# A change to a kernel

A Trainium2 kernel in raw Bass. Each change is traced through the code before it is run; then its result is given, and at the end why.

## The inputs

From the reference program:

~~~python
D_MODEL = 1024
BATCH = 1
SEQ = 1024
DEPTH = 1
N_META = 16
HEAD_DIM = 64
CONF_HEADS = 8
SC_HEADS = 8
CONF_W = CONF_HEADS * HEAD_DIM
SC_W = SC_HEADS * HEAD_DIM
MIX_W = CONF_W + SC_W
PROJ_W = 2 * CONF_W + 3 * SC_W
CONF_KERNEL = 31
SC_KERNEL = 3
N_GROUPS = 4
EXPERTS_PER_GROUP = 8
N_EXPERTS = N_GROUPS * EXPERTS_PER_GROUP
TOP_K_EXPERT = 2
D_EXPERT = 512
MOE_BLOCK = 256
EPS = 1e-6
kernel_name = "hymba_conformer_shortconv_hier_moe"
_drawn_inputs = setup_inputs
def setup_inputs(seed: int = 0) -> dict:
    key = jax.random.key(seed)
    ks = jax.random.split(key, 20)
    f32 = jnp.float32
    nrm = lambda k, shape, scale: jax.random.normal(k, shape, f32) * scale
    return {
        "x": nrm(ks[0], (BATCH, SEQ, D_MODEL), 1.0),
        "meta_tokens": nrm(ks[1], (N_META, D_MODEL), 1.0),
        "norm_mix_g": 1.0 + nrm(ks[2], (DEPTH, D_MODEL), 0.02),
        "w_in": nrm(ks[3], (DEPTH, D_MODEL, PROJ_W), D_MODEL ** -0.5),
        "conf_dw_w": nrm(ks[4], (DEPTH, CONF_KERNEL, CONF_W), CONF_KERNEL ** -0.5),
        "conf_dw_b": nrm(ks[5], (DEPTH, CONF_W), 0.02),
        "conf_ln_g": 1.0 + nrm(ks[6], (DEPTH, CONF_W), 0.02),
        "conf_ln_b": nrm(ks[7], (DEPTH, CONF_W), 0.02),
        "sc_conv_w": nrm(ks[8], (DEPTH, SC_KERNEL, SC_W), SC_KERNEL ** -0.5),
        "w_out": nrm(ks[9], (DEPTH, MIX_W, D_MODEL), MIX_W ** -0.5),
        "norm_ffn_g": 1.0 + nrm(ks[10], (DEPTH, D_MODEL), 0.02),
        "w_router_group": nrm(ks[11], (DEPTH, D_MODEL, N_GROUPS), D_MODEL ** -0.5),
        "b_router_group": nrm(ks[12], (DEPTH, N_GROUPS), 0.01),
        "w_router_expert": nrm(ks[13], (DEPTH, D_MODEL, N_EXPERTS), D_MODEL ** -0.5),
        "b_router_expert": nrm(ks[14], (DEPTH, N_EXPERTS), 0.01),
        "w_exp_gate": nrm(ks[15], (DEPTH, N_EXPERTS, D_MODEL, D_EXPERT), D_MODEL ** -0.5),
        "w_exp_up": nrm(ks[16], (DEPTH, N_EXPERTS, D_MODEL, D_EXPERT), D_MODEL ** -0.5),
        "w_exp_down": nrm(ks[17], (DEPTH, N_EXPERTS, D_EXPERT, D_MODEL), D_EXPERT ** -0.5),
        "final_norm_g": 1.0 + nrm(ks[18], (D_MODEL,), 0.02),
    }
def setup_inputs(seed=0):
    import zlib
    import numpy as np
    out = dict(_drawn_inputs(seed))
    spreads = {}
    factors = {'conf_ln_g': 3.148,
     'conf_ln_b': 3.46,
     'norm_ffn_g': 2.668,
     'b_router_group': 5.206,
     'b_router_expert': 5.513,
     'final_norm_g': 2.913}
    for name, (base, spread) in spreads.items():
        noise = np.random.default_rng([zlib.crc32(name.encode()), seed]).standard_normal(out[name].shape)
        drawn = base * np.exp(spread * noise) if base else spread * noise
        out[name] = __import__('jax').numpy.asarray(drawn.astype(out[name].dtype))
    for name, factor in factors.items():
        out[name] = (out[name] * factor).astype(out[name].dtype)
    return out
~~~

## The kernel

This version passes the check below. Parts that the changes do not touch are left out, as marked.

~~~python
import concourse.bass as bass
from concourse import mybir
from concourse.alu_op_type import AluOpType as ALU
ACT = mybir.ActivationFunctionType
AX = mybir.AxisListType
F32 = mybir.dt.float32
F32R = mybir.dt.float32r
I32 = mybir.dt.int32
U32 = mybir.dt.uint32
P = 128
D = 1024
KD = D // P
META = 16
SEQ = 1024
NT = SEQ // P
# ... lines 16 to 18 left out
TAPS, STAPS = 31, 3
# ... lines 20 to 26 left out
NG, NEG = 4, 8
NE = NG * NEG
NL = NG + NE
# ... lines 30 to 35 stand in the diff
EPS = 1e-6
OOB = 4096
class Tally:
    def __init__(self, eng, sem):
        self.eng, self.sem, self.n, self.term = eng, sem, 0, None
    def value(self):
        return self.n if self.term is None else self.term + self.n
    def step(self, ins):
        ins.then_inc(self.sem, 1)
        self.n += 1
        self.eng.wait_ge(self.sem, self.value())
    def loop(self, i, per, first=0):
        self.saved, self.per, self.first = self.n, per, first
        self.term = (i - first) * per if first else i * per
    def end(self, trips):
# ... lines 51 to 53 left out
def trunk(nc, x, meta, w_in, chan, g_mix, w_out, g_ffn, w_rt, b_rt, w_gate, w_up, w_down, g_fin, out):
    hn_rows = nc.dram_tensor("hn_rows", (SEQ, D), F32).ap()
    y_rows = nc.dram_tensor("y_rows", (2 * SEQ, D), F32).ap()
    R1, R2, R3, R4, ST, SM = 0, 66560, 107520, 140288, 157056, 206208
    base0 = (nc.sbuf_base + 31) // 32 * 32
    def at(name, shape, dt, offset):
        return nc.alloc_sbuf_tensor_at(name, shape, dt, offset=base0 + offset)
# ... lines 61 to 78 left out
    x_sc = r("x_sc", [P, 2, D])
    g_mix_b = r("g_mix_b", [P, D])
    x_sq = r("x_sq", [P, D])
    r = Bump(R4, ST)
# ... lines 83 to 86 left out
    r = Bump(R4, ST)
    sq = r("sq", [P, 2, NJ, 512])
    wo_hi = at("wo_hi", [P, KD, D], F32R, R1)
    wo_lo = at("wo_lo", [P, KD, D], F32R, R1 + KD * D * 4)
    r = Bump(R2, R3)
    m_hi = r("m_hi", [P, 2, KD, P], F32R)
    m_lo = r("m_lo", [P, 2, KD, P], F32R)
    x_res = r("x_res", [P, 2, D])
    std = at("std", [P, 2, 512], F32, r.o)
    rstd = at("rstd", [P, 2, 512], F32, r.o + 4096)
    hn = r("hn", [P, 2, D])
    hn_t = r("hn_t", [P, KD, P])
    g_ffn_b = r("g_ffn_b", [P, D])
    r = Bump(R4, ST)
    tri = r("tri", [P, P])
    ones = r("ones", [P, P])
    tri_r = r("tri_r", [P, P], F32R)
    ones_r = r("ones_r", [P, P], F32R)
# ... lines 105 to 111 stand in the diff
    a1 = r("a1", [P, NT, NG, NEG])
    a2 = r("a2", [P, NT, NG, NEG])
    a12 = r("a12", [P, NT, NE], F32R)
    dest = r("dest", [P, NT, NE])
    prod = r("prod", [P, NT, NE])
    more = r("more", [P, 7, NE])
    b_sq = r("b_sq", [P, D])
    r = Bump(R2, R3)
    one_r = r("one_r", [P, 2 * NT, P], F32R)
    one_s = r("one_s", [P, 2 * NT, SLOTS])
    val_s = r("val_s", [P, 2 * NT, 3, SLOTS], F32R)
# ... lines 123 to 126 left out
    sel = r("sel", [P, NT, NEG])
    sel2 = r("sel2", [P, NT, NEG])
    key = r("key", [P, NT, NEG])
    o1 = r("o1", [P, NT, NEG])
    o2 = r("o2", [P, NT, NEG])
# ... lines 132 to 135 left out
    w_inv = r("w_inv", [P, SLOTS])
    dd = r("dd", [P, 2, NT])
    dd_i = r("dd_i", [P, 2, NT], I32)
    sl_i = r("sl_i", [P, 2, NT], I32)
    ro_i = r("ro_i", [P, 2, NT], I32)
    sl_f = r("sl_f", [P, 2, NT])
    ro_f = r("ro_f", [P, 2, NT])
    nblk = r("nblk", [P, NE])
# ... lines 144 to 156 stand in the diff
    x_g = r("x_g", [P, D])
    y_sb = r("y_sb", [P, D])
    hid = r("hid", [P, F])
    sil = r("sil", [P, F])
# ... lines 161 to 168 stand in the diff
    chan_sb = r("chan_sb", [P, NJ * NCH])
    logit = r("logit", [P, NT, NL])
    w_rt_sb = r("w_rt_sb", [P, KD, NL])
    b_rt_b = r("b_rt_b", [P, NL])
    stat = r("stat", [P, 3, 32])
    eps = r("eps", [P, 1])
    gidx = r("gidx", [P, SLOTS], I32)
    sidx = r("sidx", [P, SLOTS], I32)
# ... lines 177 to 183 stand in the diff
    param_in = [sem(f"param_in{i}") for i in range(5)]
    g2_in = sem("g2_in")
    g3_in = sem("g3_in")
    x_full = [sem(f"x_full{i}") for i in range(NX)]
    wi_full = [sem(f"wi_full{i}") for i in range(ROLES)]
# ... lines 189 to 195 stand in the diff
    act_own = sem("act_own")
    dve_own = sem("dve_own")
    eps_ok = sem("eps_ok")
# ... lines 199 to 221 left out
    op_done = sem("op_done")
# ... lines 223 to 233 left out
    inv_in = sem("inv_in")
    inv_out = sem("inv_out")
# ... lines 236 to 247 stand in the diff
    xt_done = sem("xt_done")
    xt_h = sem("xt_h")
    xt_l = sem("xt_l")
    sil_done = sem("sil_done")
# ... lines 252 to 264 left out
    A0C, BC, FC = 0, 9, 17
    def bank(q, b):
        return ps[:, (3 * q + b) % 8, :]
    def rows(t):
        return mix[:, :, bass.ds(t * P, P)] if not isinstance(t, int) else mix[:, :, t * P:(t + 1) * P]
    def half(h):
        return slice(512 * h, 512 * h + 512)
    def quarter(q):
        return slice(256 * q, 256 * q + 256)
    def split8(ap):
# ... lines 275 to 278 left out
    def _(sp):
# ... lines 280 to 284 left out
        sp.dma_start(stage[:, GL, :], w_in[GL]).then_inc(wi_full[GL], 16)
        for n in range(NX, NT + 1):
            if n == NT:
                sp.dma_start(stage[:, UU, :], w_in[UU]).then_inc(wi_full[UU], 16)
# ... lines 289 to 291 left out
        for q in (CC, VV, BB):
            sp.dma_start(stage[:, q, :], w_in[q]).then_inc(wi_full[q], 16)
        for k in range(KD - 1):
            sp.dma_start(stage[:, WO_SLOT[k], :], w_out[k * P:(k + 1) * P, :]).then_inc(wo_full[k], 16)
        sp.dma_start(w_rt_sb[:], w_rt.rearrange("(k p) n -> p k n", p=P)).then_inc(param_in[2], 16)
        sp.dma_start(b_rt_b[:], b_rt.partition_broadcast(P)).then_inc(param_in[3], 16)
        with sp.Fori(0, NJ - 1) as j:
            for q in range(ROLES):
                sp.wait_ge(wi_l, ROLES * j + q + 1)
                sp.dma_start(stage[:, q, :], w_in[bass.ds(ROLES * j + ROLES + q, 1)].rearrange("a p n -> (a p) n")).then_inc(wi_full[q], 16)
        sp.wait_ge(wi_l, ROLES * NJ)
        sp.dma_start(stage[:, WO_SLOT[7], :], w_out[7 * P:8 * P, :]).then_inc(wo_full[7], 16)
        sp.wait_ge(proj, NJ * ROLES * 3)
# ... lines 305 to 326 stand in the diff
                sp.dma_start(hn_rows[bass.ds((2 * i + par) * P, P), :], hn[:, par, :]).then_inc(hn_out[par], 16)
                sp.dma_start(x_res[:, par, :], x[bass.ds((2 * i + par + 2) * P, P), :]).then_inc(xr_full[par], 16)
# ... lines 329 to 343 stand in the diff
            for k in range(2):
                sp.dma_start(ys[:, t, k, :], y_rows[k * SEQ + t * P:k * SEQ + (t + 1) * P, :]).then_inc(ys_full[t], 16)
# ... lines 346 to 351 left out
    def _(pool):
        own = Tally(pool, pool_own)
        nc.gpsimd.memset(x_in[:, 0, :], 0.0).then_inc(meta_zero, 1)
        own.step(nc.gpsimd.memset(ident[:], 0.0))
        nc.gpsimd.affine_select(out=ident[:], in_=ident[:], compare_op=ALU.not_equal, fill=1.0, base=0,
                                pattern=[[-1, P]], channel_multiplier=1).then_inc(consts, 1)
        nc.gpsimd.memset(ones_cw[:], 1.0 / CW).then_inc(consts, 1)
        def wi_low(q, count):
            pool.wait_ge(wi_h, count)
            nc.gpsimd.tensor_tensor(wi_lo[:, q, :], stage[:, q, :], wi_hi[:, q, :].bitcast(F32), ALU.subtract).then_inc(wi_l, 1)
        with pool.Fori(0, NJ) as j:
            for q in range(ROLES):
                wi_low(q, ROLES * j + q + 1)
        for k in range(KD):
            pool.wait_ge(wo_h, k + 1)
            nc.gpsimd.tensor_tensor(wo_lo[:, k, :], stage[:, WO_SLOT[k], :], wo_hi[:, k, :].bitcast(F32),
                                    ALU.subtract).then_inc(wo_l, 1)
# ... lines 369 to 371 left out
        own.step(nc.gpsimd.affine_select(out=tri[:], in_=tri[:], compare_op=ALU.is_gt, fill=0.0, base=0,
                                         pattern=[[1, P]], channel_multiplier=-1))
        nc.gpsimd.tensor_copy(ones_r[:], ones[:]).then_inc(rconsts, 1)
# ... lines 375 to 393 stand in the diff
        def gather(g, copies):
            if not isinstance(g, int) or g:
                pool.wait_ge(xt_done, g)
            nc.gpsimd.tensor_copy(gidx_cur[:], column(gidx, g)).then_inc(idx_ok, 1)
            pool.wait_ge(idx_ok, copies)
            nc.gpsimd.indirect_dma_start(out=x_g[:], out_offset=None, in_=hn_rows,
                                         in_offset=bass.IndirectOffsetOnAxis(ap=gidx_cur[:, 0:1].bitcast(U32), axis=0),
                                         bounds_check=g + SEQ - 1, oob_is_err=False).then_inc(gathered, 16)
        def scatter(g, copies):
            if not isinstance(g, int) or g:
                pool.wait_ge(y_out, g * 16)
            nc.gpsimd.tensor_copy(sidx_cur[:], column(sidx, g)).then_inc(idx_ok, 1)
            pool.wait_ge(idx_ok, copies)
            pool.wait_ge(y_ev, g + 1)
            nc.gpsimd.indirect_dma_start(out=y_rows,
                                         out_offset=bass.IndirectOffsetOnAxis(ap=sidx_cur[:, 0:1].bitcast(U32), axis=0),
# ... lines 410 to 415 left out
        with pool.Fori(1, MAX_LAST + 1) as i:
            with pool.If(i < last):
# ... lines 418 to 423 left out
    def _(act):
        own = Tally(act, act_own)
        act.wait_ge(eps_ok, 1)
        def mean_root(src, junk_out, column, done):
# ... lines 428 to 430 left out
            nc.scalar.activation(rt, ssq, ACT.Sqrt, bias=eps[:], scale=1.0 / D).then_inc(done, 1)
# ... lines 432 to 440 left out
        def wi_split(q, full):
            act.wait_ge(wi_full[q], full)
            nc.scalar.copy(wi_hi[:, q, :], stage[:, q, :]).then_inc(wi_h, 1)
# ... lines 444 to 454 left out
        def body_a(j, split_next):
# ... lines 456 to 462 left out
            for b, (t0, n) in enumerate(BLK):
                act.wait_ge(proj, 15 * j + 6 + b + 1)
                nc.scalar.copy(c_sb[:, t0:t0 + n], bank(CC, b)[:, 0:n]).then_inc(ev_act, 1)
# ... lines 466 to 475 left out
        for k in range(KD):
            act.wait_ge(wo_full[k], 16)
            nc.scalar.copy(wo_hi[:, k, :], stage[:, WO_SLOT[k], :]).then_inc(wo_h, 1)
        def m_split(t, par):
            if not isinstance(t, int) or t >= 2:
                act.wait_ge(op_done, t - 1)
            nc.scalar.copy(m_hi[:, par], rows(t)).then_inc(mh_done, 1)
# ... lines 483 to 486 left out
        def deviation(h):
            act.wait_ge(var_done, h + 1)
            nc.scalar.activation(std[:, h, :], ps[:, 6 + h, :], ACT.Sqrt, bias=eps[:]).then_inc(std_done, 1)
# ... lines 490 to 510 left out
        def hnt_copy(t):
            act.wait_ge(hturned, t + 1)
            for b in range(2):
                ins = nc.scalar.copy(hn_t[:, 4 * b:4 * b + 4, :], split8(ps[:, 4 + b, :]))
            ins.then_inc(hnt_done, 1)
        b_root(0)
        with act.Fori(0, 3) as i:
# ... lines 518 to 522 left out
            own.end(3)
        hnt_copy(6)
        b_root(7)
        hnt_copy(7)
        act.wait_ge(exp_in, 1)
# ... lines 528 to 538 stand in the diff
                ins = nc.scalar.copy(xt_hi[:, 4 * b:4 * b + 4, :], ps[:, 4 + b, :].rearrange("p (k c) -> p k c", c=P))
            ins.then_inc(xt_h, 1)
# ... lines 541 to 598 stand in the diff
            nc.scalar.activation(stat[:, 1, FC + t:FC + t + 1], stat[:, 0, FC + t:FC + t + 1], ACT.Sqrt, bias=eps[:],
                                 scale=1.0 / D).then_inc(froot, 1)
    @block.vector
    def _(dve):
# ... lines 603 to 612 left out
        def a0_lo(n, t0, w):
            dve.wait_ge(xh_done, n + 1)
            for b in range(2):
                hi, lo = (a[:, 4 * b:4 * b + 4, t0:t0 + w] for a in (xn_hi, xn_lo))
                ins = v.tensor_tensor(lo, split8(ps[:, 4 + 2 * (n % 2) + b, :])[:, :, 0:w], hi.bitcast(F32), ALU.subtract)
# ... lines 618 to 627 left out
        def body_a(j, first, second):
# ... lines 629 to 634 left out
            def taps(lo, hi):
                y = line(0)
                for k in range(lo, hi):
                    src = a_buf[:, k:k + SEQ]
# ... lines 639 to 660 left out
            for k in range(STAPS):
                src = cv[:, META - STAPS + 1 + k:META - STAPS + 1 + k + SEQ]
# ... lines 663 to 682 left out
        def center(h):
            dve.wait_ge(mean_done, h + 1)
            for j in range(NJ):
                v.tensor_tensor(mix[:, j, half(h)], mix[:, j, half(h)], ps[:, 4 + h, :], ALU.subtract).then_inc(cent_done, 1)
# ... lines 687 to 699 left out
        def m_low(t, par):
            dve.wait_ge(mh_done, t + 1)
            v.tensor_tensor(m_lo[:, par], rows(t), m_hi[:, par].bitcast(F32), ALU.subtract).then_inc(ml_done, 1)
        def h_rows(t, par, full):
            dve.wait_ge(xr_full[par], full)
            dve.wait_ge(op_done, t + 1)
# ... lines 706 to 718 left out
        def logits(t, par):
            dve.wait_ge(rt_done, t + 1)
            o = logit[:, bass.ds(t, 1), :].rearrange("p a n -> p (a n)") if not isinstance(t, int) else logit[:, t, :]
            v.tensor_tensor(o, ps[:, 6 + par, 0:NL], b_rt_b[:], ALU.add).then_inc(lg_done, 1)
# ... lines 723 to 737 left out
        with dve.Fori(0, 2) as i:
# ... lines 739 to 744 left out
            own.end(2)
        logits(5, 1)
        h_rows(7, 1, 64)
        hn_rows_of(7, 1, 48)
# ... lines 749 to 755 stand in the diff
        def spread(ap, n):
            return ap.unsqueeze(2).broadcast_to([P, ap.shape[1], n])
# ... lines 758 to 761 left out
        v.tensor_tensor(g_sh[:], lg_g, spread(m_g, NG), ALU.subtract).then_inc(exp_in, 1)
        def first_max(src, top, n, keybuf, onehot):
            step(v.tensor_tensor(keybuf, src, spread(top, n), ALU.is_equal))
            step(v.tensor_tensor(keybuf, keybuf, over_tiles(rev[:, NEG - n:NEG]), ALU.mult))
            step(v.tensor_reduce(k_m, keybuf, AX.X, ALU.max))
            step(v.tensor_tensor(onehot, keybuf, spread(k_m, n), ALU.is_equal))
        first_max(lg_g, m_g, NG, g_key[:], g_one[:])
        one4 = g_one[:].unsqueeze(3).broadcast_to([P, NT, NG, NEG])
        step(v.tensor_tensor(a1[:], lg_e, one4, ALU.mult))
        step(v.tensor_reduce(sel[:], a1[:].rearrange("p t g e -> p t e g"), AX.X, ALU.add))
        step(v.tensor_reduce(m_1, sel[:], AX.X, ALU.max))
        first_max(sel[:], m_1, NEG, key[:], o1[:])
        step(v.scalar_tensor_tensor(out=sel2[:], in0=o1[:], scalar=-3.0e38, in1=sel[:], op0=ALU.mult, op1=ALU.add))
        step(v.tensor_reduce(m_2, sel2[:], AX.X, ALU.max))
        v.tensor_tensor(diff, m_2, m_1, ALU.subtract).then_inc(exp_in, 1)
        first_max(sel2[:], m_2, NEG, key[:], o2[:])
        for a, o in ((a1, o1), (a2, o2)):
            step(v.tensor_tensor(a[:], o[:].unsqueeze(2).broadcast_to([P, NT, NG, NEG]), one4, ALU.mult))
        flat1, flat2 = (a[:].rearrange("p t g e -> p t (g e)") for a in (a1, a2))
        v.tensor_tensor(a12[:], flat1, flat2, ALU.add).then_inc(a_ready, 1)
# ... lines 782 to 789 left out
        step(v.tensor_tensor(wk_lo[:], wk[:], wk_hi[:].bitcast(F32), ALU.subtract))
        dve.wait_ge(ranks, 1)
        step(v.tensor_tensor(more[:], over_tiles(ps[:, 6, 0:NE], 7), thr[:], ALU.is_gt))
        step(v.tensor_reduce(nblk[:], more[:].rearrange("p b e -> p e b"), AX.X, ALU.add))
        step(v.tensor_scalar(nblk[:], nblk[:], 1.0, None, ALU.add))
        step(v.tensor_tensor_scan(s_end[:], ones[:, 0:NE], nblk[:], 0.0, ALU.mult, ALU.add))
        step(v.tensor_tensor(s_beg[:], s_end[:], nblk[:], ALU.subtract))
        step(v.scalar_tensor_tensor(out=dest[:], in0=over_tiles(s_beg[:]), scalar=float(P),
                                    in1=ps[:, 7, 0:NT * NE].rearrange("p (t e) -> p t e", e=NE), op0=ALU.mult, op1=ALU.add))
        for k, a in enumerate((flat1, flat2)):
            step(v.tensor_tensor(prod[:], dest[:], a, ALU.mult))
            step(v.tensor_reduce(dd[:, k, :], prod[:], AX.X, ALU.add))
        step(v.tensor_copy(dd_i[:], dd[:]))
        step(v.tensor_scalar(sl_i[:], dd_i[:], 7, None, ALU.arith_shift_right))
        step(v.tensor_scalar(ro_i[:], dd_i[:], P - 1, None, ALU.bitwise_and))
        step(v.tensor_copy(sl_f[:], sl_i[:]))
        step(v.tensor_copy(ro_f[:], ro_i[:]))
        for k in range(2):
            a = slice(k * NT, k * NT + NT)
            v.tensor_tensor(one_r[:, a, :], over_tiles(iota_r[:]), spread(ro_f[:, k, :], P), ALU.is_equal).then_inc(inv_in, 1)
            v.tensor_tensor(one_s[:, a, :], over_tiles(iota_s[:]), spread(sl_f[:, k, :], SLOTS), ALU.is_equal).then_inc(inv_in, 1)
            dve.wait_ge(inv_in, 5 * k + 2)
# ... lines 812 to 832 stand in the diff
                ins = v.tensor_tensor(xt_lo[:, 4 * b:4 * b + 4, :], split8(ps[:, 4 + b, :]),
                                      xt_hi[:, 4 * b:4 * b + 4, :].bitcast(F32), ALU.subtract)
            ins.then_inc(xt_l, 1)
# ... lines 836 to 882 stand in the diff
            v.scalar_tensor_tensor(out=ys[:, t, 1, :], in0=ys[:, t, 0, :], scalar=stat[:, 2, FC + t:FC + t + 1],
                                   in1=g_fin_b[:], op0=ALU.mult, op1=ALU.mult).then_inc(o_done, 1)
        dve.wait_ge(g3_in, 16)
        for t in range(NT):
            dve.wait_ge(ys_full[t], 32)
            step(v.tensor_tensor(split8(ys[:, t, 0, :]), rows(t), split8(ys[:, t, 0, :]), ALU.add))
            v.tensor_tensor(ys[:, t, 0, :], ys[:, t, 0, :], ys[:, t, 1, :], ALU.add).then_inc(z_done, 1)
# ... lines 890 to 894 left out
    def _(pe):
        mm = nc.tensor.matmul
        def three(o, s_hi, s_lo, m_hi_, m_lo_, start, stop):
            mm(o, s_hi, m_hi_, start=start, stop=False)
            mm(o, s_hi, m_lo_, start=False, stop=False)
            return mm(o, s_lo, m_hi_, start=False, stop=stop)
        pe.wait_ge(consts, 2)
        def turn(src, banks, step_k):
            for k in range(KD):
                ins = nc.tensor.transpose(ps[:, banks + k // 4, (k % 4) * P:(k % 4 + 1) * P],
                                          src[:, k:D:KD] if step_k else src[:, k * P:(k + 1) * P], ident[:])
# ... lines 906 to 960 left out
        def out_proj(t, par):
# ... lines 962 to 964 left out
            for b in range(2):
                for k in range(KD):
                    ins = three(ps[:, 2 * par + b, :], m_hi[:, par, k, :], m_lo[:, par, k, :],
                                wo_hi[:, k, 512 * b:512 * b + 512], wo_lo[:, k, 512 * b:512 * b + 512], k == 0, k == KD - 1)
            ins.then_inc(op_done, 1)
        def turn_h(t, par):
            pe.wait_ge(hn_done, t + 1)
            if not isinstance(t, int) or t >= 1:
                pe.wait_ge(hnt_done, t)
            turn(hn[:, par, :], 4, False).then_inc(hturned, 1)
        def router(t, par):
            pe.wait_ge(hnt_done, t + 1)
            for k in range(KD):
                ins = mm(ps[:, 6 + par, 0:NL], hn_t[:, k, :], w_rt_sb[:, k, :], start=k == 0, stop=k == KD - 1)
            ins.then_inc(rt_done, 1)
        pe.wait_ge(wo_l, KD)
# ... lines 981 to 984 left out
        with pe.Fori(0, 3) as i:
            for k in range(2):
                out_proj(2 * i + 2 + k, k)
                router(2 * i + k, k)
                turn_h(2 * i + 1 + k, 1 - k)
# ... lines 990 to 996 stand in the diff
        mm(ps[:, 7, 0:NT * NE], tri_r[:], a12[:].rearrange("p t e -> p (t e)"), start=True, stop=False)
        for t in range(NT - 1):
            ins = mm(ps[:, 7, (t + 1) * NE:NT * NE].rearrange("p (t e) -> p t e", e=NE), ones_r[:],
                     a12[:, t, :].unsqueeze(1).broadcast_to([P, NT - 1 - t, NE]), start=False, stop=t == NT - 2)
        ins.then_inc(ranks, 1)
        for a in range(2 * NT):
            if a % NT == 0:
                pe.wait_ge(inv_in, 5 * (a // NT) + 5)
            ins = mm(ps[:, 6, 0:3 * SLOTS], one_r[:, a, :], val_s[:, a].rearrange("p k s -> p (k s)"),
# ... lines 1006 to 1014 stand in the diff
        def turn_hid(s):
            pe.wait_ge(hid_done, s + 1)
# ... lines 1017 to 1063 stand in the diff
           final_norm_g):
    import numpy as np
    import concourse.bacc as bacc
# ... lines 1067 to 1071 left out
    parts = a["w_in"][0].reshape(KD, P, 5, NJ, P)[:, :, [1, 0, 3, 4, 2]]
    w_in_l = np.ascontiguousarray(parts.transpose(3, 2, 1, 0, 4)).reshape(NJ * ROLES, P, KD * P)
    chan = np.concatenate([a["cw"][0], a["cb"], a["lg"], a["lb"], a["sw"][0]], axis=0)
    chan = np.ascontiguousarray(chan.reshape(NCH, NJ, P).transpose(2, 1, 0)).reshape(P, NJ * NCH)
    arrays = {
# ... lines 1077 to 1080 left out
        "w_gate": a["wg"][0], "w_up": a["wu"][0], "w_down": a["wd"][0], "g_fin": a["g_fin"],
# ... lines 1082 to 1085 left out
    args.append(nc.dram_tensor("out_0", (SEQ, D), F32, kind="ExternalOutput").ap())
    trunk(nc, *args)
    r = run_bass_kernel_spmd(nc, [{f"in_{k}": v for k, v in arrays.items()}], core_ids=[0])
    return r.results[0]["out_0"].reshape(1, SEQ, D)
~~~

## The check

Each version is built for the chip and then run in the instruction-level simulator with its race detector on. The run must end, and the outputs must be finite and agree with the reference within bounds. A version can fail by a data race, a semaphore race, a deadlock, NaN or inf, wrong values, a read of memory that it has not written, or a refusal by the build. The simulator fills memory that was never written with NaN and refuses most reads of bytes that still belong to an earlier tile.

## Change 1, to the kernel above

~~~diff
--- before.py
+++ after.py
@@ -30,6 +30,8 @@
 F = 512
 KF = F // P
 GUC, DNC = 8, 4
+NC = GUC + DNC
+RING = 6
 MAXB = 2 * SEQ // P
 MAX_LAST = NE + MAXB - 2
 SLOTS = MAX_LAST + 4
@@ -105,7 +107,6 @@
     iota_r = r("iota_r", [P, P])
     iota_s = r("iota_s", [P, SLOTS])
     part = r("part", [P, 1])
-    part1 = r("part1", [P, 1])
     rev = r("rev", [P, NEG])
     thr = r("thr", [P, 7, NE])
     asg_id = r("asg_id", [P, 2, NT])
@@ -144,13 +145,12 @@
     s_end = r("s_end", [P, NE])
     s_beg = r("s_beg", [P, NE])
     junk = r("junk", [P, NE])
-    tab = r("tab", [P, 3])
-    gu_hi = at("gu_hi", [P, GUC, D], F32R, R1)
-    gu_lo = at("gu_lo", [P, GUC, D], F32R, R1 + GUC * D * 4)
-    dn_hi = at("dn_hi", [P, DNC, D], F32R, R2)
-    dn_lo = at("dn_lo", [P, DNC, D], F32R, R2 + DNC * D * 4)
-    xt_hi = at("xt_hi", [P, KD, P], F32R, R2 + 2 * DNC * D * 4)
-    xt_lo = at("xt_lo", [P, KD, P], F32R, R2 + 2 * DNC * D * 4 + D * 4)
+    tab = r("tab", [P, 1])
+    stage_odd = at("stage_odd", [P, NC, D], F32, R1)
+    raw = at("raw", [P, ST // 4 + NC * D], F32, R1)
+    ring = [at(f"ring{i}", [P, 2, D], F32R, R1 + NC * D * 4 + 8 * D * i if i < 2 else R2 + 8 * D * (i - 2)) for i in range(RING)]
+    xt_hi = at("xt_hi", [P, KD, P], F32R, R2 + 8 * D * (RING - 2))
+    xt_lo = at("xt_lo", [P, KD, P], F32R, R2 + 8 * D * (RING - 2) + D * 4)
     r = Bump(R4, ST)
     ht_hi = r("ht_hi", [P, KF, P], F32R)
     ht_lo = r("ht_lo", [P, KF, P], F32R)
@@ -161,8 +161,8 @@
     r = Bump(R1, R3)
     ys = r("ys", [P, NT, 2, D])
     f_sq = r("f_sq", [P, D])
-    g_fin_b = at("g_fin_b", [P, D], F32, R2 + 2 * DNC * D * 4)
-    stage = at("stage", [P, GUC + DNC, D], F32, ST)
+    g_fin_b = at("g_fin_b", [P, D], F32, R2 + 8 * D * (RING - 2))
+    stage = at("stage", [P, NC, D], F32, ST)
     r = Bump(SM, SM + 6624)
     ident = r("ident", [P, P])
     ones_cw = r("ones_cw", [P, P])
@@ -177,7 +177,9 @@
     wgt = r("wgt", [P, SLOTS])
     gidx_cur = r("gidx_cur", [P, 1], I32)
     sidx_cur = r("sidx_cur", [P, 1], I32)
-    slot_tab = r("slot_tab", [1, 3 * SLOTS + 1], I32)
+    slot_expert = r("slot_expert", [1, SLOTS], I32)
+    slot_even = r("slot_even", [1, SLOTS], I32)
+    expert_last = r("expert_last", [1, NE], I32)
     ps = nc.alloc_psum_tensor("ps", [P, 8, 512], F32)
     def sem(name):
         return nc.alloc_semaphore(name)
@@ -189,7 +191,7 @@
     wo_full = [sem(f"wo_full{i}") for i in range(KD)]
     xr_full = [sem(f"xr_full{i}") for i in range(2)]
     hn_out = [sem(f"hn_out{i}") for i in range(2)]
-    st_full = [sem(f"st_full{i}") for i in range(GUC + DNC)]
+    st_full = [sem(f"st_full{i}") for i in range(NC)]
     consts = sem("consts")
     rconsts = sem("rconsts")
     pool_own = sem("pool_own")
@@ -236,12 +238,9 @@
     tab_in = sem("tab_in")
     tab_out = sem("tab_out")
     tables = sem("tables")
-    gu_h = sem("gu_h")
-    gu_l = sem("gu_l")
-    dn_h = sem("dn_h")
-    dn_l = sem("dn_l")
-    gu_used = sem("gu_used")
-    dn_used = sem("dn_used")
+    part_h = sem("part_h")
+    part_l = sem("part_l")
+    used = sem("used")
     idx_ok = sem("idx_ok")
     xg_zero = sem("xg_zero")
     gathered = sem("gathered")
@@ -305,22 +304,21 @@
         sp.dma_start(g_ffn_b[:], g_ffn.partition_broadcast(P)).then_inc(g2_in, 16)
         for t in range(2):
             sp.dma_start(x_res[:, t, :], x[t * P:(t + 1) * P, :]).then_inc(xr_full[t], 16)
-        def load_expert(e, first, n, waits):
-            for c in range(first, first + n):
-                if waits is not None:
-                    s, v = waits
-                    sp.wait_ge(s, v + (c - first) + 1)
-                if c < GUC:
-                    src, q = (w_up if c % 2 else w_gate), c // 2
-                    ap = src[e].rearrange("(p k) f -> p (k f)", k=KD)[:, q * D:(q + 1) * D] if isinstance(e, int) else \
-                        src[bass.ds(e, 1)].rearrange("a (p k) f -> (a p) (k f)", k=KD)[:, q * D:(q + 1) * D]
-                else:
-                    q = c - GUC
-                    ap = w_down[e].rearrange("(p k) d -> p (k d)", k=KF)[:, q * D:(q + 1) * D] if isinstance(e, int) else \
-                        w_down[bass.ds(e, 1)].rearrange("a (p k) d -> (a p) (k d)", k=KF)[:, q * D:(q + 1) * D]
-                sp.dma_start(stage[:, c, :], ap).then_inc(st_full[c], 16)
+        def load_chunk(e, c, place):
+            if c < GUC:
+                src, k, q = (w_up if c % 2 else w_gate), KD, c // 2
+            else:
+                src, k, q = w_down, KF, c - GUC
+            if isinstance(e, int):
+                ap = src[e].rearrange("(p k) f -> p (k f)", k=k)
+            else:
+                ap = src[bass.ds(e, 1)].rearrange("a (p k) f -> (a p) (k f)", k=k)
+            if not isinstance(e, int) or e:
+                sp.wait_ge(st_full[c], e * 16)
+            sp.dma_start(place[:, c, :], ap[:, q * D:(q + 1) * D]).then_inc(st_full[c], 16)
         sp.wait_ge(wo_l, KD)
-        load_expert(0, 0, GUC + DNC, None)
+        for c in range(NC):
+            load_chunk(0, c, stage)
         with sp.Fori(0, 3) as i:
             for par in range(2):
                 sp.wait_ge(hn_done, 2 * i + par + 1)
@@ -329,15 +327,35 @@
         for t in (6, 7):
             sp.wait_ge(hn_done, t + 1)
             sp.dma_start(hn_rows[t * P:(t + 1) * P, :], hn[:, t % 2, :]).then_inc(hn_out[t % 2], 16)
-        load_expert(1, 0, GUC, (gu_l, 0))
-        with sp.Fori(0, NE - 2) as e:
-            load_expert(e + 2, 0, GUC, (gu_l, e * GUC + GUC))
-            load_expert(e + 1, GUC, DNC, (dn_l, e * DNC))
-        load_expert(NE - 1, GUC, DNC, (dn_l, DNC * (NE - 2)))
+        sp.wait_ge(op_done, NT)
+        for c in range(NC):
+            load_chunk(1, c, stage_odd)
         sp.wait_ge(tables, 1)
-        last = sp.value_load(slot_tab[0:1, 3 * SLOTS:3 * SLOTS + 1], min_val=NE - 1, max_val=MAX_LAST)
+        def last_slot(e):
+            return sp.value_load(expert_last[0:1, bass.ds(e, 1)] if not isinstance(e, int) else expert_last[0:1, e:e + 1],
+                                 min_val=0, max_val=MAX_LAST)
+        def load_gate_up(e, place):
+            slot = last_slot(e - 2)
+            for c in range(GUC):
+                sp.wait_ge(part_l, slot * NC + c + 1)
+                load_chunk(e, c, place)
+        def load_down(e, place):
+            slot = last_slot(e - 2)
+            for c in range(GUC, NC):
+                sp.wait_ge(part_l, slot * NC + NC + c + 1)
+                load_chunk(e, c, place)
+        load_gate_up(2, stage)
+        with sp.Fori(0, (NE - 4) // 2) as i:
+            load_gate_up(2 * i + 3, stage_odd)
+            load_down(2 * i + 2, stage)
+            load_gate_up(2 * i + 4, stage)
+            load_down(2 * i + 3, stage_odd)
+        load_gate_up(NE - 1, stage_odd)
+        load_down(NE - 2, stage)
+        load_down(NE - 1, stage_odd)
+        last = sp.value_load(expert_last[0:1, NE - 1:NE], min_val=NE - 1, max_val=MAX_LAST)
         sp.wait_ge(xt_l, last + 2)
-        sp.wait_ge(gu_used, last * GUC + GUC)
+        sp.wait_ge(used, last * NC + GUC - DNC)
         sp.dma_start(g_fin_b[:], g_fin.partition_broadcast(P)).then_inc(g3_in, 16)
         sp.wait_ge(y_out, last * 16 + 16)
         for t in range(NT):
@@ -375,19 +393,16 @@
         nc.gpsimd.tensor_copy(tri_r[:], tri[:]).then_inc(rconsts, 1)
         for ap, pattern, base, cm in (
                 (iota_r[:], [[1, P]], 0, 0), (iota_s[:], [[1, SLOTS]], 0, 0), (part[:], [[0, 1]], 0, 1),
-                (part1[:], [[0, 1]], 1, 1), (rev[:], [[-1, NEG]], NEG, 0), (thr[:], [[P, 7], [0, NE]], P, 0),
+                (rev[:], [[-1, NEG]], NEG, 0), (thr[:], [[P, 7], [0, NE]], P, 0),
                 (asg_id[:], [[SEQ, 2], [P, NT]], -OOB, 1)):
             nc.gpsimd.iota(ap, pattern=pattern, base=base, channel_multiplier=cm,
                            allow_small_or_imprecise_dtypes=True).then_inc(rconsts, 1)
-        for c in range(GUC):
-            pool.wait_ge(gu_h, c + 1)
-            nc.gpsimd.tensor_tensor(gu_lo[:, c, :], stage[:, c, :], gu_hi[:, c, :].bitcast(F32), ALU.subtract).then_inc(gu_l, 1)
         for h in range(2):
             pool.wait_ge(hn_out[h], 16 * NT // 2)
         pool.wait_ge(inv_in, 10)
         nc.gpsimd.memset(x_g[:], 0.0).then_inc(xg_zero, 1)
         pool.wait_ge(tables, 1)
-        last = pool.value_load(slot_tab[0:1, 3 * SLOTS:3 * SLOTS + 1], min_val=NE - 1, max_val=MAX_LAST)
+        last = pool.value_load(expert_last[0:1, NE - 1:NE], min_val=NE - 1, max_val=MAX_LAST)
         pool.wait_ge(xg_zero, 1)
         def column(table, g):
             return table[:, g:g + 1] if isinstance(g, int) else table[:, bass.ds(g, 1)]
@@ -528,11 +543,15 @@
         nc.scalar.activation(g_ex[:], g_sh[:], ACT.Exp).then_inc(exp_out, 1)
         act.wait_ge(exp_in, 2)
         nc.scalar.activation(vec[:, 5, :], vec[:, 4, :], ACT.Exp).then_inc(exp_out, 1)
-        def gu_split(e1, c, used):
-            if used is not None:
-                act.wait_ge(gu_used, used + c + 1)
-            act.wait_ge(st_full[c], e1 * 16 + 16)
-            nc.scalar.copy(gu_hi[:, c, :], stage[:, c, :]).then_inc(gu_h, 1)
+        def source(even, c):
+            if isinstance(even, int):
+                return (stage if even else stage_odd)[:, c, :]
+            return raw[:, bass.ds(even * (ST // 4) + c * D, D)]
+        def split(n, place, c, e, even):
+            if not isinstance(n, int) or n >= RING:
+                act.wait_ge(used, n - RING + 1)
+            act.wait_ge(st_full[c], e * 16 + 16)
+            nc.scalar.copy(ring[place % RING][:, 0, :], source(even, c)).then_inc(part_h, 1)
         def xt_copy(count):
             act.wait_ge(xt_done, count)
             for b in range(2):
@@ -541,58 +560,56 @@
         def ht_copy(s):
             act.wait_ge(ht_done, s + 1)
             nc.scalar.copy(ht_hi[:], ps[:, 6, :].rearrange("p (k c) -> p k c", c=P)).then_inc(ht_h, 1)
-        def y_copy(s, copies):
-            act.wait_ge(dn_used, s * DNC + DNC)
+        def y_copy(s, count, copies):
+            act.wait_ge(used, count)
             act.wait_ge(idx_ok, copies)
             for n in range(2):
                 ins = nc.scalar.activation(y_sb[:, 512 * n:512 * n + 512], ps[:, 2 + n, :], ACT.Copy,
                                            scale=wgt[:, bass.ds(s, 1)])
             ins.then_inc(y_ev, 1)
         act.wait_ge(op_done, NT)
-        for c in range(GUC):
-            gu_split(0, c, None)
+        split(0, 0, 0, 0, 1)
+        split(1, 1, 1, 0, 1)
         act.wait_ge(tables, 1)
-        last = act.value_load(slot_tab[0:1, 3 * SLOTS:3 * SLOTS + 1], min_val=NE - 1, max_val=MAX_LAST)
-        def body_c(s, first_step):
-            g = 0 if first_step else s + 1
-            e = act.value_load(slot_tab[0:1, bass.ds(g, 1)], min_val=0, max_val=NE - 1) if not first_step else 0
-            beg = act.value_load(slot_tab[0:1, bass.ds(g + SLOTS, 1)], min_val=0, max_val=1) if not first_step else 1
-            end = act.value_load(slot_tab[0:1, bass.ds(g + 2 * SLOTS, 1)] if not first_step else
-                                 slot_tab[0:1, 2 * SLOTS:2 * SLOTS + 1], min_val=0, max_val=1)
-            with act.If(end > 0):
-                for c in range(GUC):
-                    gu_split(e + 1, c, g * GUC)
-                    if c == 3 and not first_step:
-                        ht_copy(s)
-            with act.Else():
-                if not first_step:
-                    ht_copy(s)
-                else:
-                    act.wait_ge(gu_used, 1)
-            act.wait_ge(gu_used, g * GUC + GUC)
-            nc.scalar.activation(sil[:], ps[:, 0, :], ACT.Silu).then_inc(sil_done, 1)
-            xt_copy(g + 2)
-            def dn_split():
-                for c in range(DNC):
-                    if not first_step:
-                        act.wait_ge(dn_used, s * DNC + c + 1)
-                    act.wait_ge(st_full[GUC + c], e * 16 + 16)
-                    nc.scalar.copy(dn_hi[:, c, :], stage[:, GUC + c, :]).then_inc(dn_h, 1)
-            if first_step:
-                dn_split()
-            else:
-                with act.If(beg > 0):
-                    dn_split()
-                y_copy(s, 2 * s + 5)
+        last = act.value_load(expert_last[0:1, NE - 1:NE], min_val=NE - 1, max_val=MAX_LAST)
+        def expert_of(g):
+            e, even = (t[0:1, bass.ds(g, 1)] if not isinstance(g, int) else t[0:1, g:g + 1] for t in (slot_expert, slot_even))
+            return act.value_load(e, min_val=0, max_val=NE - 1), act.value_load(even, min_val=0, max_val=1)
         xt_copy(1)
-        body_c(None, True)
+        for c in range(2, GUC):
+            split(c, c, c, 0, 1)
+        act.wait_ge(used, GUC)
+        nc.scalar.activation(sil[:], ps[:, 0, :], ACT.Silu).then_inc(sil_done, 1)
+        xt_copy(2)
+        after = expert_of(1)
+        for c in range(2):
+            split(GUC + c, 2 + c, c, *after)
         with act.Fori(0, MAX_LAST + 1) as s:
             with act.If(s < last):
-                body_c(s, False)
+                now, before, after = expert_of(s + 1), expert_of(s), expert_of(s + 2)
+                n = s * NC + GUC
+                for c in range(2, GUC):
+                    if c == 6:
+                        ht_copy(s)
+                    split(n + c, 2 + c, c, *now)
+                act.wait_ge(used, n + GUC)
+                nc.scalar.activation(sil[:], ps[:, 0, :], ACT.Silu).then_inc(sil_done, 1)
+                xt_copy(s + 3)
+                for c in range(GUC, NC):
+                    split(n + c, 2 + c, c, *before)
+                with act.If(s + 1 < last):
+                    for c in range(2):
+                        split(n + NC + c, 2 + c, c, *after)
+                with act.Else():
+                    for c in range(2):
+                        split(n + NC + c, 2 + c, GUC + c, *now)
+                y_copy(s, n + NC, 2 * s + 5)
             with act.Else():
                 with act.If(s < last + 1):
                     ht_copy(s)
-                    y_copy(s, 2 * s + 4)
+                    for c in range(2, DNC):
+                        split(s * NC + GUC + c, 2 + c, GUC + c, NE - 1, 0)
+                    y_copy(s, s * NC + NC, 2 * s + 4)
         for t in range(NT):
             act.wait_ge(z_done, t + 1)
             own.step(nc.scalar.activation(f_sq[:], ys[:, t, 0, :], ACT.Square, accum_out=stat[:, 0, FC + t:FC + t + 1]))
@@ -749,7 +766,7 @@
         logits(6, 0)
         logits(7, 1)
         dve.wait_ge(lg_done, NT)
-        dve.wait_ge(rconsts, 9)
+        dve.wait_ge(rconsts, 8)
         step = own.step
         lg_g = logit[:, :, 0:NG]
         lg_e = logit[:, :, NG:NL].rearrange("p t (g e) -> p t g e", g=NG)
@@ -812,21 +829,24 @@
             for i, value in enumerate((asg_id[:], wk_hi[:].bitcast(F32), wk_lo[:].bitcast(F32))):
                 v.tensor_tensor(val_s[:, a, i, :], one_s[:, a, :], spread(value[:, k, :], SLOTS), ALU.mult).then_inc(inv_in, 1)
         step(v.tensor_scalar(junk[:], s_end[:], part[:], 0.0, ALU.is_le, ALU.add, accum_out=tab[:, 0:1]))
-        step(v.tensor_scalar(junk[:], s_beg[:], part[:], 0.0, ALU.is_equal, ALU.add, accum_out=tab[:, 1:2]))
-        step(v.tensor_scalar(junk[:, 0:NE - 1], s_end[:, 0:NE - 1], part1[:], 0.0, ALU.is_equal, ALU.add, accum_out=tab[:, 2:3]))
-        step(v.tensor_scalar(tab[:, 0:1], tab[:, 0:1], float(NE - 1), None, ALU.min))
-        v.tensor_scalar(slot_tab[0:1, 3 * SLOTS:3 * SLOTS + 1], s_end[0:1, NE - 1:NE], -1.0, None, ALU.add).then_inc(tab_in, 1)
+        v.tensor_scalar(tab[:, 0:1], tab[:, 0:1], float(NE - 1), None, ALU.min).then_inc(tab_in, 1)
+        step(v.tensor_scalar(expert_last[:], s_end[0:1, :], -1.0, None, ALU.add))
         dve.wait_ge(inv_out, 1)
         step(v.tensor_scalar(sidx[:], ps[:, 6, 0:SLOTS], float(OOB), None, ALU.add))
         step(v.tensor_scalar(gidx[:], sidx[:], OOB + SEQ - 1, None, ALU.bitwise_and))
         step(v.tensor_copy(w_inv[:], ps[:, 6, SLOTS:2 * SLOTS]))
         step(v.tensor_tensor(wgt[:], ps[:, 6, 2 * SLOTS:3 * SLOTS], w_inv[:], ALU.add))
         dve.wait_ge(tab_out, 1)
-        v.tensor_copy(slot_tab[0:1, 0:3 * SLOTS].rearrange("p (k s) -> p k s", s=SLOTS),
-                      ps[0:1, 5, 0:3 * P].rearrange("p (k s) -> p k s", s=P)[:, :, 0:SLOTS]).then_inc(tables, 1)
-        def gu_low(e1, c):
-            dve.wait_ge(gu_h, e1 * GUC + c + 1)
-            v.tensor_tensor(gu_lo[:, c, :], stage[:, c, :], gu_hi[:, c, :].bitcast(F32), ALU.subtract).then_inc(gu_l, 1)
+        step(v.tensor_copy(slot_expert[:], ps[0:1, 5, 0:SLOTS]))
+        v.tensor_scalar(slot_even[:], slot_expert[:], 1, 1, ALU.bitwise_and, ALU.bitwise_xor).then_inc(tables, 1)
+        def source(even, c):
+            if isinstance(even, int):
+                return (stage if even else stage_odd)[:, c, :]
+            return raw[:, bass.ds(even * (ST // 4) + c * D, D)]
+        def low(n, place, c, even, inc=1):
+            dve.wait_ge(part_h, n + 1)
+            r_ = ring[place % RING]
+            v.tensor_tensor(r_[:, 1, :], source(even, c), r_[:, 0, :].bitcast(F32), ALU.subtract).then_inc(part_l, inc)
         def xt_low(count):
             dve.wait_ge(xt_h, count)
             for b in range(2):
@@ -836,47 +856,38 @@
         def ht_low(s):
             dve.wait_ge(ht_h, s + 1)
             v.tensor_tensor(ht_lo[:], split8(ps[:, 6, :]), ht_hi[:].bitcast(F32), ALU.subtract).then_inc(ht_l, 1)
-        dve.wait_ge(gu_l, GUC)
         dve.wait_ge(tables, 1)
-        last = dve.value_load(slot_tab[0:1, 3 * SLOTS:3 * SLOTS + 1], min_val=NE - 1, max_val=MAX_LAST)
-        def body_c(s, first_step):
-            g = 0 if first_step else s + 1
-            e = dve.value_load(slot_tab[0:1, bass.ds(g, 1)], min_val=0, max_val=NE - 1) if not first_step else 0
-            beg = dve.value_load(slot_tab[0:1, bass.ds(g + SLOTS, 1)], min_val=0, max_val=1) if not first_step else 1
-            end = dve.value_load(slot_tab[0:1, bass.ds(g + 2 * SLOTS, 1)] if not first_step else
-                                 slot_tab[0:1, 2 * SLOTS:2 * SLOTS + 1], min_val=0, max_val=1)
-            with dve.If(end > 0):
-                for c in range(GUC):
-                    gu_low(e + 1, c)
-                    if c == 3 and not first_step:
-                        ht_low(s)
-            with dve.Else():
-                if not first_step:
-                    ht_low(s)
-                else:
-                    dve.wait_ge(gu_used, 1)
+        last = dve.value_load(expert_last[0:1, NE - 1:NE], min_val=NE - 1, max_val=MAX_LAST)
+        def even_of(g):
+            return dve.value_load(slot_even[0:1, bass.ds(g, 1)], min_val=0, max_val=1)
+        def hidden(g):
             dve.wait_ge(sil_done, g + 1)
             v.tensor_tensor(hid[:], ps[:, 1, :], sil[:], ALU.mult).then_inc(hid_done, 1)
-            xt_low(g + 2)
-            def dn_low():
-                for c in range(DNC):
-                    dve.wait_ge(dn_h, e * DNC + c + 1)
-                    v.tensor_tensor(dn_lo[:, c, :], stage[:, GUC + c, :], dn_hi[:, c, :].bitcast(F32),
-                                    ALU.subtract).then_inc(dn_l, 1)
-            if first_step:
-                dn_low()
-            else:
-                with dve.If(beg > 0):
-                    dn_low()
-                dve.nop()
+        low(0, 0, 0, 1)
+        low(1, 1, 1, 1)
         xt_low(1)
-        body_c(None, True)
+        for c in range(2, GUC):
+            low(c, c, c, 1, 1 + DNC if c == GUC - 1 else 1)
+        hidden(0)
+        xt_low(2)
         with dve.Fori(0, MAX_LAST + 1) as s:
             with dve.If(s < last):
-                body_c(s, False)
+                now, before = even_of(s + 1), even_of(s)
+                n = s * NC + GUC
+                for c in range(GUC):
+                    if c == 6:
+                        ht_low(s)
+                    low(n + c, 2 + c, c, now)
+                hidden(s + 1)
+                xt_low(s + 3)
+                for c in range(GUC, NC):
+                    low(n + c, 2 + c, c, before)
             with dve.Else():
                 with dve.If(s < last + 1):
-                    ht_low(s)
+                    for c in range(DNC):
+                        if c == 2:
+                            ht_low(s)
+                        low(s * NC + GUC + c, 2 + c, GUC + c, 0)
         def f_out(t):
             dve.wait_ge(froot, t + 1)
             step(v.reciprocal(stat[:, 2, FC + t:FC + t + 1], stat[:, 1, FC + t:FC + t + 1]))
@@ -990,7 +1001,7 @@
         router(6, 0)
         turn_h(7, 1)
         router(7, 1)
-        pe.wait_ge(rconsts, 9)
+        pe.wait_ge(rconsts, 8)
         pe.wait_ge(a_ready, 1)
         for t in range(NT):
             mm(ps[:, 6, 0:NE], ones_r[:], a12[:, t, :], start=t == 0, stop=t == NT - 1)
@@ -1006,9 +1017,7 @@
                      start=a == 0, stop=a == 2 * NT - 1)
         ins.then_inc(inv_out, 1)
         pe.wait_ge(tab_in, 1)
-        for k in range(3):
-            ins = mm(ps[0:1, 5, k * P:(k + 1) * P], tab[:, k:k + 1], ident[:], start=True, stop=True)
-        ins.then_inc(tab_out, 1)
+        mm(ps[0:1, 5, 0:P], tab[:], ident[:], start=True, stop=True).then_inc(tab_out, 1)
         def turn_x(count):
             pe.wait_ge(gathered, count * 16)
             turn(x_g[:], 4, True).then_inc(xt_done, 1)
@@ -1017,47 +1026,46 @@
             for k in range(KF):
                 ins = nc.tensor.transpose(ps[:, 6, k * P:(k + 1) * P], hid[:, k:F:KF], ident[:])
             ins.then_inc(ht_done, 1)
-        def gate_up(g, e, middle):
+        def gate_up(g, place, middle):
             pe.wait_ge(xt_l, g + 1)
             if middle is not None:
                 pe.wait_ge(hid_done, middle + 1)
             for c in range(GUC):
-                pe.wait_ge(gu_l, e * GUC + c + 1)
+                pe.wait_ge(part_l, g * NC + c + 1)
+                r_ = ring[(place + c) % RING]
                 for kk in range(2):
                     k = 2 * (c // 2) + kk
                     cols = slice(512 * kk, 512 * kk + 512)
-                    ins = three(ps[:, c % 2, :], xt_hi[:, k, :], xt_lo[:, k, :], gu_hi[:, c, cols], gu_lo[:, c, cols],
+                    ins = three(ps[:, c % 2, :], xt_hi[:, k, :], xt_lo[:, k, :], r_[:, 0, cols], r_[:, 1, cols],
                                 k == 0, k == KD - 1)
-                ins.then_inc(gu_used, 1)
+                ins.then_inc(used, 1)
                 if c == 3 and middle is not None:
                     turn_hid(middle)
-        def down(s, e):
+        def down(s, count, place):
             pe.wait_ge(ht_l, s + 1)
             for c in range(DNC):
-                pe.wait_ge(dn_l, e * DNC + c + 1)
+                pe.wait_ge(part_l, count + c + 1)
+                r_ = ring[(place + c) % RING]
                 for n in range(2):
                     cols = slice(512 * n, 512 * n + 512)
-                    ins = three(ps[:, 2 + n, :], ht_hi[:, c, :], ht_lo[:, c, :], dn_hi[:, c, cols], dn_lo[:, c, cols],
+                    ins = three(ps[:, 2 + n, :], ht_hi[:, c, :], ht_lo[:, c, :], r_[:, 0, cols], r_[:, 1, cols],
                                 c == 0, c == DNC - 1)
-                ins.then_inc(dn_used, 1)
+                ins.then_inc(used, 1)
         pe.wait_ge(tables, 1)
-        last = pe.value_load(slot_tab[0:1, 3 * SLOTS:3 * SLOTS + 1], min_val=NE - 1, max_val=MAX_LAST)
+        last = pe.value_load(expert_last[0:1, NE - 1:NE], min_val=NE - 1, max_val=MAX_LAST)
         turn_x(1)
         gate_up(0, 0, None)
-        pe.wait_ge(xt_l, 1)
         turn_x(2)
         with pe.Fori(0, MAX_LAST + 1) as s:
             with pe.If(s < last):
-                e = pe.value_load(slot_tab[0:1, bass.ds(s + 1, 1)], min_val=0, max_val=NE - 1)
-                e_before = pe.value_load(slot_tab[0:1, bass.ds(s, 1)], min_val=0, max_val=NE - 1)
-                gate_up(s + 1, e, s)
+                gate_up(s + 1, 2, s)
                 pe.wait_ge(xt_l, s + 2)
                 turn_x(s + 3)
-                down(s, e_before)
+                down(s, s * NC + NC + GUC, 2 + GUC)
             with pe.Else():
                 with pe.If(s < last + 1):
                     turn_hid(s)
-                    down(s, NE - 1)
+                    down(s, s * NC + NC, 2)
     block_cm.__exit__(None, None, None)
 def kernel(x, meta_tokens, norm_mix_g, w_in, conf_dw_w, conf_dw_b, conf_ln_g, conf_ln_b, sc_conv_w, w_out, norm_ffn_g,
            w_router_group, b_router_group, w_router_expert, b_router_expert, w_exp_gate, w_exp_up, w_exp_down,
~~~

### Trace

1. Hunks in order.
- Constants: `NC` = 12, `RING` = 6.
- `part1` goes; the `rconsts` waits drop from 9 to 8.
- `tab` becomes [P,1]. New buffers are `stage_odd` (R1), `raw` (R1 up to the end of `stage`), six `ring` tiles, and `xt_hi/lo` and `g_fin_b` rewritten at R2+8·D·4.
- `slot_tab` is split into `slot_expert`, `slot_even`, `expert_last`.
- Six semaphores become `part_h`, `part_l`, `used`.
- SP: `load_chunk`, even experts into `stage`, odd ones into `stage_odd`.
- Pool: the `gu_lo` block goes, with its `gu_h` waits.
- ACT `split`, DVE `low`, PE `gate_up`/`down` all run through the ring. PSUM banks are unchanged.

2. Layout in bytes. `stage_odd` covers 0 to 49152. `ring0` is at 49152 and `ring1` ends at 65536, below R2 = 66560. `ring2` to `ring5` cover 66560 to 99328. `xt_hi/lo` end at 107520 = R3. `raw` has 39264+12288 = 51552 elements, which is 206208 bytes = SM. With even=1 its offset is 157056 bytes = ST, with even=0 it is R1. For the small region, `slot_tab` took (3·50+1)·4 = 604 bytes with SLOTS = 46+4 = 50. The three new tables take 200+200+128 = 528, and about 576 with 32-byte padding, so nothing grows.

3. Old tenants of the ring bytes. `split(0..)` and `split(1..)` write `ring0/1`, which lie over `wo_lo`, after `act.wait_ge(op_done, NT)`. `ring2..4` lie over `one_r`, `one_s`, `val_s` (`ring5` over `hn`) and are first written after `act.wait_ge(tables, 1)`. `tables` follows `inv_out`, the last PE read of those. `stage_odd` lies over `wo_hi/wo_lo` and is loaded after `sp.wait_ge(op_done, NT)`. All three are ordered.

4. Tables. The `rconsts` count is two copies plus six iotas = 8, matching both waits. The `min` on `tab` increments `tab_in` after a stepped write. `expert_last`, `slot_expert` are stepped before the instruction that increments `tables`. `1, 1, bitwise_and, bitwise_xor` on I32 gives 1 for an even expert; both operations are bitwise and both tensors are I32.

5. The sequence number n. ACT splits n = 0..7 for slot 0, then n = 8, 9 as chunks 0, 1 of slot 1 into places 2, 3. In trip s, base n = 12s+8: n+2..n+7 are gate/up chunks of slot s+1, n+8..n+11 down chunks of slot s, n+12, n+13 the first two of the next trip. Place check: (12s+8+c) mod 6 = (2+c) mod 6, as written. On the last inner trip (s+1 = last) the Else gives down chunks 0, 1 of slot `last`, and the outer Else gives chunks 2, 3 at n = 12·last+10, +11. DVE's order agrees: `low(n + c, 2 + c, c, now)` for c = 0..7, `low(n + c, 2 + c, c, before)` for c = 8..11, and the final four at 12·last+8+c.

6. `used` counts one per chunk in the same order: 8 after slot 0, 12s+16 after `gate_up(s+1)`, 12s+20 after `down(s)`. `split` waits `used >= n-5`, that is the consumer of n−6 in the same place. Silu waits n+GUC = 12s+16, `y_copy` waits n+NC = 12s+20. The final SP wait, 12·last+4, is `down(last-1)` minus four, that is `gate_up(last)` finished: 12(last−1)+16 = 12·last+4. It matches.

7. `part_l`. After `low(0)` to `low(6)` it holds 1..7. The call `low(c, c, c, 1, 1 + DNC if c == GUC - 1 else 1)` then adds 5 in one increment, so the value goes from 7 to 12. From n = 8 on, `low(n)` leaves n+5. `gate_up(g)` waits 12g+c+1. For g = s+1, n = 12s+8+c gives 12s+13+c, which agrees. `down(s)` waits 12s+20+c+1; n = 12s+16+c gives 12s+21+c, which agrees. The final `down` waits 12·last+13+c against n = 12·last+8+c, also agreeing.

8. Does any wait name a value the jump skips? `gate_up(0, 0, None)` at c = 7 runs `pe.wait_ge(part_l, g * NC + c + 1)` with 8. The semaphore never holds 8; it goes from 7 to 12. SP's `load_gate_up(2, stage)` waits slot·12+c+1, which is also 8 at c = 7 when expert 0 has one slot. All increments of `part_l` come from DVE, and only the +5 increment can meet a wait for 8, so the data order holds on hardware. The wait still sits at a value in the middle of a single increment. Every other printed wait on a compute semaphore in this kernel lands on a reached value. The Trainium skill, "Trainium Kernel Development and Optimization", lists under its constraints that compute semaphores increment by 1. This increment of 5 departs from that. How the detector treats a wait inside a jump, the Trainium skill does not say. The suspicion stays open, and it occurs in slot 0 on every schedule.

9. `st_full`. Before loading expert e, SP waits `st_full[c] >= 16e`, so only one DMA per semaphore is in flight. ACT waits 16e+16 for the chunk of expert e. Can the count have moved on by then? Expert e+1's load may raise it to 16e+32, but that needs 16e+16 first, so the wait still means expert e landed. When an expert spans two slots the same wait is repeated and is met already.

10. Overwrite of a stage. Gate/up chunk c of expert e is loaded after `part_l >= slot·12+c+1` with slot the last of e−2, which is DVE's read of that chunk; ACT's read precedes it through `part_h`. Down chunks wait slot·12+12+c+1 for c = 8..11, equal to 12·slot+21.., the `low` of `down(slot)`. The largest case is expert 31, waiting on expert 29's last slot, at most last−2. Reads through `raw` reach bytes written under the names `stage` and `stage_odd`; these are fixed-address aliases, and each read follows its `st_full` wait.

11. Deadlock in trip 0. ACT splits n = 10..13, needing `used` 5..8, met by slot 0. `ht_copy(0)` needs `turn_hid(0)` after PE chunk 3 (n = 11), whose `low` needs only `part_h` 12. n = 14 needs `used` 9. Down splits n = 16..19 need `used` 11..14. n = 20, 21 need 15, 16 and expert-of-slot-2 weights. SP issues `load_gate_up(e)` before `load_down(e-1)`: for one slot each, gate/up of expert 3 waits slot 1's lows (trip 0), down of expert 2 waits `down(0)` lows (trip 0, end), gate/up of 4 waits slot 2's lows (trip 1). Down of expert 2 is first needed in trip 2. No cycle appears.

12. `y_sb` and banks 2, 3: `down(s+1)` needs lows behind ACT splits issued after `y_copy(s)`, but no wait names `y_ev` in the printed `down`. On the last slot, chunks 0, 1 are split before `y_copy(last-1)`; `down(last)` waits `ht_l`, behind `ht_copy(last)`, which ACT issues after that `y_copy`. ACT's FIFO order, carried on by `ht_h` and `ht_l`, stands between them, an order met late.

13. Weighing. Counts, places and addresses agree throughout. The first irregular event is the wait for `part_l` = 8 against the jump 7 to 12, met in slot 0 on every schedule; it is forecast to be reported as a semaphore race. A build refusal of the increment of 5 is less likely, and the late order of step 12 ranks below both. A pass remains plausible if the jump is accepted.

Verdict before the run: it fails with a semaphore race (chance of passing: 36 in 100).

### Result

The version read memory that it had not written, or went out of bounds.

~~~text
RuntimeError: Attempt to read data for sbuf tensor raw_119 (id: 76) accessed memory that's potentially conflicting with
  - stage_odd_118 (line 62, 
~~~

## Trying a fix

The message refuses a read through `raw_119`, id 76, because bytes it reads still belong to `stage_odd_118`. Line 62 belongs to the `stage_odd_118` entry and falls on the allocation in `at`; the text is cut after it. SP writes the odd experts as `place[:, c, :]` of `stage_odd`. After eight static splits, ACT calls `expert_of(1)` and `split(8, ...)`. If slot 1 holds expert 1, `even` is 0 and `raw[:, bass.ds(even * (ST // 4) + c * D, D)]` starts at R1. No instruction ever writes `raw`. Step 10 saw these aliases but took the `st_full` wait as enough. The change's `raw` line and both `source` helpers set it off. Each read must use the written name, so ACT and DVE need a branch on `even`; reads of `stage` through `raw` need it too.

~~~diff
--- before.py
+++ after.py
@@ -148,5 +148,4 @@
     tab = r("tab", [P, 1])
     stage_odd = at("stage_odd", [P, NC, D], F32, R1)
-    raw = at("raw", [P, ST // 4 + NC * D], F32, R1)
     ring = [at(f"ring{i}", [P, 2, D], F32R, R1 + NC * D * 4 + 8 * D * i if i < 2 else R2 + 8 * D * (i - 2)) for i in range(RING)]
     xt_hi = at("xt_hi", [P, KD, P], F32R, R2 + 8 * D * (RING - 2))
@@ -544,13 +543,18 @@
         act.wait_ge(exp_in, 2)
         nc.scalar.activation(vec[:, 5, :], vec[:, 4, :], ACT.Exp).then_inc(exp_out, 1)
-        def source(even, c):
-            if isinstance(even, int):
-                return (stage if even else stage_odd)[:, c, :]
-            return raw[:, bass.ds(even * (ST // 4) + c * D, D)]
         def split(n, place, c, e, even):
             if not isinstance(n, int) or n >= RING:
                 act.wait_ge(used, n - RING + 1)
             act.wait_ge(st_full[c], e * 16 + 16)
-            nc.scalar.copy(ring[place % RING][:, 0, :], source(even, c)).then_inc(part_h, 1)
+            def high(buf):
+                nc.scalar.copy(ring[place % RING][:, 0, :], buf[:, c, :]).then_inc(part_h, 1)
+            if isinstance(even, int):
+                high(stage if even else stage_odd)
+            else:
+                with act.If(even > 0):
+                    high(stage)
+                with act.Else():
+                    high(stage_odd)
+                act.nop()
         def xt_copy(count):
             act.wait_ge(xt_done, count)
@@ -840,12 +844,17 @@
         step(v.tensor_copy(slot_expert[:], ps[0:1, 5, 0:SLOTS]))
         v.tensor_scalar(slot_even[:], slot_expert[:], 1, 1, ALU.bitwise_and, ALU.bitwise_xor).then_inc(tables, 1)
-        def source(even, c):
-            if isinstance(even, int):
-                return (stage if even else stage_odd)[:, c, :]
-            return raw[:, bass.ds(even * (ST // 4) + c * D, D)]
         def low(n, place, c, even, inc=1):
             dve.wait_ge(part_h, n + 1)
             r_ = ring[place % RING]
-            v.tensor_tensor(r_[:, 1, :], source(even, c), r_[:, 0, :].bitcast(F32), ALU.subtract).then_inc(part_l, inc)
+            def rest(buf):
+                v.tensor_tensor(r_[:, 1, :], buf[:, c, :], r_[:, 0, :].bitcast(F32), ALU.subtract).then_inc(part_l, inc)
+            if isinstance(even, int):
+                rest(stage if even else stage_odd)
+            else:
+                with dve.If(even > 0):
+                    rest(stage)
+                with dve.Else():
+                    rest(stage_odd)
+                dve.nop()
         def xt_low(count):
             dve.wait_ge(xt_h, count)
~~~

Every read of an expert chunk now uses the name that SP's DMA wrote, and exactly one arm of each branch increments `part_h` or `part_l`, so all counts stay. The waits remain before the branches, and removing `raw` takes no space. The nested `If` blocks inside the loop may trouble the build; the `nop` after each keeps its end from standing directly before an outer `Else`. Later slots were never reached, so a hidden race or the jump in `part_l` could still show. Chance of passing: 77 in 100.

The patched version passed the check.

The run confirms that reading `stage` and `stage_odd` by name satisfies the check; the patched version was not run on a chip. ACT and DVE read the same bytes behind the same waits, so only the check is quieted. The patch gives up the single read at a register offset for a branch per chunk. "so ACT and DVE need a branch on `even`" is too strong: by the check's rule, writing and reading every chunk through `raw` should also make the names match. Neither `nop` was tested alone.

## Why change 1 failed

The rule that decides the case is the check's own: the simulator refuses most reads of bytes that still belong to another tensor, whatever semaphore orders the read.

Before the change, DMA, ACT, Pool and DVE all reached the expert weights under the one name `stage`, so owner and reader agreed. By the code, `act.wait_ge(st_full[c], e * 16 + 16)` orders the read behind the load, so only the checker objects; a chip was not run.

The trace in hindsight. Step 10 stood on the fault and dismissed it with the words "these are fixed-address aliases, and each read follows its `st_full` wait". It assumed that correct addresses and ordering suffice. The question to ask of a new tensor name is which printed line writes through it.

Step 8 raised the jump of `part_l` from 7 to 12, and step 13 forecast a semaphore race from it. That forecast was false: the patched version keeps `then_inc(part_l, inc)` with its increment of 5 and every wait on `part_l`, and it passes. All these increments come from DVE in order, and only the one of 5 can meet the wait for 8.

The late order of step 12 lies in lines that the patch leaves alone, and no race was reported there. The "minus four" of step 6 holds: `down(last-1)` ends at 12·last+8, and four less is 12·last+4.

To carry over. When a change reads through a tensor that lies over another at fixed addresses, check that whatever last writes those bytes writes them under the name that is read; this simulator refuses most reads of bytes last written under another tensor, even behind a correct semaphore wait.
